# A change to a kernel

A Trainium2 kernel in Tile for eight cores. Each change is traced through the code before it is run; then its result is given, and at the end why.

## The inputs

From the reference program:

~~~python
D_MODEL = 1024
BATCH = 1
SEQ = 512
DEPTH = 2
GRID_W = 64
CTX_LEN = 256
ROPE_THETA = 10000.0
NORM_EPS = 1e-6
SUBLN_EPS = 1e-5
LN_EPS = 1e-5
Q_BLOCK = 128
A_GROUPS = 8
A_WIDTH = D_MODEL // 2
A_GROUP_DIM = A_WIDTH // A_GROUPS
A_CHUNK = 128
B_HEADS = 4
B_HEAD_DIM = 64
B_V_DIM = 2 * B_HEAD_DIM
B_WIDTH = B_HEADS * B_V_DIM
B_QK = B_HEADS * 2 * B_HEAD_DIM
EVEN_IN = 3 * A_WIDTH + 2 * B_QK + 2 * B_WIDTH
EVEN_MIX = A_WIDTH + B_WIDTH
EVEN_SPLITS = (A_WIDTH, 2 * A_WIDTH, 3 * A_WIDTH, 3 * A_WIDTH + B_QK,
               3 * A_WIDTH + 2 * B_QK, 3 * A_WIDTH + 2 * B_QK + B_WIDTH)
C_HEADS = 8
C_NOPE = 128
C_ROPE = 64
C_V = 128
C_Q_RANK = 256
C_KV_RANK = 128
C_WIDTH = C_HEADS * C_V
ODD_IN = C_Q_RANK + C_KV_RANK + C_ROPE + C_WIDTH
ODD_SPLITS = (C_Q_RANK, C_Q_RANK + C_KV_RANK, C_Q_RANK + C_KV_RANK + C_ROPE)
N_EVEN = (DEPTH + 1) // 2
N_ODD = DEPTH // 2
kernel_name = 'hybrid_gmlp_diffattn_mla_prefix_dit'
F32 = jnp.float32
~~~

The reference program's inputs, by name, type and shape, before any split over the cores:

~~~text
x: bfloat16 [1, 512, 1024]
c: bfloat16 [1, 1024]
ctx: bfloat16 [1, 256, 1024]
c_ctx: bfloat16 [1024]
norm_w: bfloat16 [2, 1024]
ada_w: bfloat16 [2, 1024, 3072]
ada_b: bfloat16 [2, 3072]
even_w_in: bfloat16 [1, 1024, 3584]
a_ws: bfloat16 [1, 8, 128, 128]
a_bs: bfloat16 [1, 8, 128]
a_ln_w: bfloat16 [1, 512]
a_ln_b: bfloat16 [1, 512]
b_lq1: bfloat16 [1, 64]
b_lk1: bfloat16 [1, 64]
b_lq2: bfloat16 [1, 64]
b_lk2: bfloat16 [1, 64]
b_subln_w: bfloat16 [1, 128]
even_w_out: bfloat16 [1, 1024, 1024]
odd_w_in: bfloat16 [1, 1024, 1472]
c_q_norm_w: bfloat16 [1, 256]
c_wq_b: bfloat16 [1, 256, 1536]
c_kv_norm_w: bfloat16 [1, 128]
c_wkv_b: bfloat16 [1, 128, 2048]
odd_w_out: bfloat16 [1, 1024, 1024]
final_w: bfloat16 [1024]
~~~

## The kernel

This version passes the check below. Parts that the changes do not touch are left out, as marked.

~~~python
import math
import numpy as np
import concourse.bass as bass
from concourse import mybir
from concourse.libnrt import PhysicalAddress, get_dma_mask_from_physical, logical_to_physical_core_id
BF = mybir.dt.bfloat16
FH = mybir.dt.float16
F32 = mybir.dt.float32
ACT = mybir.ActivationFunctionType
OP = mybir.AluOpType
AX = mybir.AxisListType
GROUPS = [list(range(8))]
CORES = ("core_a", "core_b", "hbm")
PAIRS = ("core_a", "core_b")
P = 128
LAM_INIT = 0.8 - 0.6 * math.exp(-0.3 * 0)
def input_shard_spec():
    return {
        "ada_w": (None, None, CORES),
        "ada_b": (None, CORES),
        "c_wq_b": (None, None, CORES),
        "c_wkv_b": (None, None, CORES),
        "a_ws": (None, PAIRS, None, None),
        "a_bs": (None, PAIRS, None),
        "a_ln_w": (None, PAIRS),
        "a_ln_b": (None, PAIRS),
    }
# ... lines 28 to 33 left out
    def part(fn, neg=False):
        a = np.ones((64, 8))
        b = np.ones((64, 64))
        for d in range(64):
            f = d % 16
            sg = -1.0 if (neg and (d % 32) < 16) else 1.0
            if d < 32:
                a[d] = sg * fn(rows[:, f])
            else:
                b[d] = sg * fn(cols[:, f])
        return a, b
# ... lines 45 to 81 left out
def kernel(tc, ins, outs):
# ... lines 83 to 87 left out
    E = mybir.EngineType
    def after(dma, inst):
        tc.add_manual_dep(dma.ins, inst.ins.name,
                          mybir.DependencyInfo(mybir.DependencyClass.Sync, mybir.DependencyReason.DATA),
                          reason="paced load")
    from contextlib import ExitStack
    with ExitStack() as st:
        sb = st.enter_context(tc.sbuf_pool(name="sb", bufs=1))
        wk = st.enter_context(tc.sbuf_pool(name="wk", bufs=2))
        pbig = st.enter_context(tc.psum_pool(name="pbig", bufs=2))
        pacc = st.enter_context(tc.psum_pool(name="pacc", bufs=2))
        ptr = st.enter_context(tc.psum_pool(name="ptr", bufs=1))
        pts = st.enter_context(tc.psum_pool(name="pts", bufs=1))
        st.enter_context(tc.manual_schedule(engines={E.PE, E.Activation, E.DVE, E.Pool, E.SP}))
        def big(name, shape=(P, 2, 512), dt=F32):
            return pbig.tile(list(shape), dt, name=name, tag="big")
        def acc(name, shape=(P, 512), dt=F32):
            return pacc.tile(list(shape), dt, name=name, tag="acc")
        turn = [0]
        def trp(name, shape, dt=F32):
            n = int(np.prod(shape[1:])) * mybir.dt.size(dt)
            turn[0] ^= 1
            if turn[0] or n > 1536:
                turn[0] = 1
                return ptr.tile(list(shape), dt, name=name, tag="tr")
            return pts.tile(list(shape), dt, name=name, tag="ts")
        dz = sb.tile([P, P], BF, name="dz")
        def warm(n, out):
            for _ in range(n):
                nc.tensor.matmul(out, dz[:], dz[:], start=True, stop=True)
        def tile(name, shape, dt=F32, tag=None):
            return sb.tile(list(shape), dt, name=name, tag=tag or name)
        mm = nc.tensor.matmul
        V, A, G = nc.vector, nc.scalar, nc.gpsimd
        aw = ins["ada_w"]
        ada0 = tile("ada0", [P, 8, 384], BF)
        for i in range(2):
            nc.sync.dma_start(out=ada0[:, 4 * i:4 * i + 4, :], in_=aw[0].rearrange("(p k) c -> p k c", k=8)[:, 4 * i:4 * i + 4, :])
        cmat = tile("cmat", [P, 2 * P], FH)
        cond = tile("cond", [P, 2, 8], BF)
        A.dma_start(out=cond[:, 0, :], in_=ins["c"][0].rearrange("(p k) -> p k", k=8))
        A.dma_start(out=cond[:, 1, :], in_=ins["c_ctx"].rearrange("(p k) -> p k", k=8))
        A.dma_start(out=cmat[:], in_=c_mat[:, 0:2 * P])
# ... lines 131 to 133 left out
        G.dma_start(out=rowsA[0:16, :], in_=ins["norm_w"].rearrange("l (b c) -> (l b) c", c=P))
        G.dma_start(out=rowsA[16:22, :], in_=ins["ada_b"].rearrange("l (b c) -> (l b) c", c=P))
        pid = nc.sync.partition_id()
        half = pid % 2
        hb = pid // 2
# ... lines 139 to 141 left out
        for t in range(2):
            nc.sync.dma_start(out=xt[:, t:t + 1, :], in_=xl_v[:, bass.ds(half, 1), t:t + 1, :].rearrange("p f t d -> p (f t) d"))
        nc.sync.dma_start(out=xt[:, 2:3, :], in_=xc_v[:, bass.ds(half, 1), :])
        wv = ins["even_w_in"][0].rearrange("(k p) (s h c) -> p k s h c", p=P, s=7, h=4)
        SRC = {"au": 0, "av": 1, "az": 2, "q": 3, "k": 4, "bv": 5, "bz": 6}
        W = {}
        def load_seg(nm):
            W[nm] = tile("W_" + nm, [P, 8, P], BF)
            return nc.sync.dma_start(out=W[nm][:], in_=wv[:, :, SRC[nm], bass.ds(hb, 1), :].rearrange("p k h c -> p k (h c)"))
        load_seg("k")
        chalf = tile("chalf", [P, 224])
# ... lines 153 to 174 left out
        def rsqrt_sum(out, ss, eps):
            G.tensor_scalar(out=out, in0=ss, scalar1=eps, scalar2=None, op0=OP.add)
            G.tensor_tensor(out=out, in0=out, in1=mhalf[0:ss.shape[0], 0:ss.shape[-1]], op=OP.pow)
        condf = tile("condf", [P, 2, 8])
        V.tensor_copy(condf[:], cond[:])
        V.tensor_copy(idb[:], idh)
        cth = tile("cth", [P, 2, 8])
        A.activation(out=cth[:], in_=condf[:], func=ACT.Tanh, scale=0.5)
        V.scalar_tensor_tensor(out=condf[:], in0=cth[:], scalar=1.0, in1=condf[:], op0=OP.add, op1=OP.mult)
        sc = tile("sc", [P, 8, 2], FH)
        V.tensor_scalar(out=sc[:], in0=condf[:].rearrange("p c k -> p k c"), scalar1=0.5, scalar2=None, op0=OP.mult)
        kps = ptr.tile([P, 384], F32, name="ps_k", tag="tr")
        warm(40, kps[:, 0:P])
        def ada_mm(w, pool_tile):
            pm = pool_tile[:, 0:6].rearrange("p (a b) -> p a b", a=3)
            for j in range(3):
                for k in range(8):
                    mm(pm[:, j, :], w[:, k, j * P:(j + 1) * P], sc[:, k, :], start=(k == 0), stop=(k == 7))
            return pm
        def ada_mine(pm, layer):
            mine = tile("mine%d" % layer, [P, 3, 2])
            i = V.tensor_tensor(out=mine[:], in0=pm,
                                in1=vcA[:, 16 + 3 * layer:19 + 3 * layer].unsqueeze(2).to_broadcast([P, 3, 2]), op=OP.add)
            return mine, i
        vr = acc("vrA", (P, 22), BF)
        nc.tensor.transpose(vr[:], rowsA[:], idb[0:22, 0:22])
        vcA = tile("vcA", [P, 22])
        V.tensor_copy(vcA[:], vr[:])
        pm0 = ada_mm(ada0, pts.tile([P, 8], F32, name="pm0", tag="ts"))
        mine0, gate0 = ada_mine(pm0, 0)
        ev0 = tile("ev0", [P, 8, 3, 2])
        d = nc.sync.dma_start(out=chalf[:], in_=c_half[bass.ds(half, 1), :, :].rearrange("a p c -> p (a c)"))
        after(d, gate0)
        load_seg("q")
        for i, nm in enumerate(["b_lq1", "b_lk1", "b_lq2", "b_lk2"]):
            nc.sync.dma_start(out=lv[:, i, :], in_=ins[nm][:, :])
        load_seg("av")
        load_seg("au")
# ... lines 213 to 215 left out
        xA = big("xA", (P, 2, 8, P), FH)
        xB = acc("xB", (P, 8, P), FH)
        xp = {0: xA[:, 0], 1: xA[:, 1], 2: xB[:]}
        xh = {}
        def x_sq(t, eng):
            junk = wk.tile([P, 1024], BF, name="junk", tag="junk")
            if eng is A:
                A.activation(out=junk[:], in_=xt[:, t, :], func=ACT.Square, accum_out=ss0[:, t:t + 1])
            else:
                V.scalar_tensor_tensor(out=junk[:], in0=xt[:, t, :], scalar=1.0, in1=xt[:, t, :], op0=OP.mult, op1=OP.mult,
                                       accum_out=ss0[:, t:t + 1])
        def x_h(t):
            xh[t] = wk.tile([P, 1024], FH, name="xh", tag="xh", bufs=3)
            V.tensor_scalar(out=xh[t][:], in0=xt[:, t, :], scalar1=r0[:, t:t + 1], scalar2=32.0, op0=OP.mult, op1=OP.mult)
        def x_tr(t):
            for k in range(8):
                nc.tensor.transpose(xp[t][:, k, :], xh[t][:, k * P:(k + 1) * P], idh)
# ... lines 233 to 255 left out
        G.dma_start(out=rowsB[0:1, :], in_=ins["b_subln_w"][:, :])
        G.dma_start(out=rowsB[1:2, :], in_=ins["a_ln_w"][:, :])
        G.dma_start(out=bs2[:], in_=ins["a_bs"][0])
        G.dma_start(out=sel2[:], in_=c_mat[0:2, 2 * P:3 * P])
        G.dma_start(out=lnb[:], in_=ins["a_ln_b"][:, :].to_broadcast([P, P]))
# ... lines 261 to 263 left out
        V.scalar_tensor_tensor(out=s0[:], in0=m0[:, 8:16, :], scalar=1.0,
                               in1=vcA[:, 0:8].unsqueeze(2).to_broadcast([P, 8, 2]), op0=OP.add, op1=OP.mult)
        xm = tile("xm", [P, 8, 384], FH)
        kT = [tile("kT0", [P, 384], FH), tile("kT1", [P, 384], FH)]
        qT = tile("qT", [P, 384], FH)
        krps = pts.tile([P, 256], F32, name="ps_kr", tag="ts")
        qps = acc("ps_q", (P, 384))
        kcp = big("kcp")
        def k_lat(k):
            mm(kps[:, 0:256], W["k"][:, k, :], xm[:, k, 0:256], start=(k == 0), stop=(k == 7))
        def k_ctx(k):
            mm(kcp[:, 0, 0:P], W["k"][:, k, :], xm[:, k, 256:384], start=(k == 0), stop=(k == 7))
        def k_rot(k):
            mm(krps[:], Wkr[:, k, :], xm[:, k, 0:256], start=(k == 0), stop=(k == 7))
        def q_all(k):
            mm(qps[:], W["q"][:, k, :], xm[:, k, :], start=(k == 0), stop=(k == 7))
        for k in range(8):
            V.tensor_scalar(out=xm[:, k, 0:256].rearrange("p (a b) -> p a b", a=2), in0=xA[:, :, k, :],
                            scalar1=s0[:, k, 0:1], scalar2=m0[:, k, 0:1], op0=OP.mult, op1=OP.add)
            A.activation(out=xm[:, k, 256:384], in_=xB[:, k, :], func=ACT.Identity, scale=s0[:, k, 1:2], bias=m0[:, k, 1:2])
            k_lat(k)
            if k >= 1:
# ... lines 286 to 293 left out
        for k in range(4, 8):
            q_all(k)
        def proj(ps, seg, ks=range(8)):
            for k in ks:
                mm(ps, W[seg][:, k, :], xm[:, k, :], start=(k == 0), stop=(k == 7))
        def rope(t1in, t2in, sn, dst):
            t1 = wk.tile([P, 256], F32, name="t1", tag="t1")
            V.tensor_tensor(out=t1[:], in0=t1in, in1=cosF, op=OP.mult)
            t2 = wk.tile([P, 256], F32, name="t2", tag="t2")
            V.tensor_tensor(out=t2[:], in0=t2in(), in1=sn, op=OP.mult)
            return V.tensor_tensor(out=dst[:, 0:256], in0=t1[:], in1=t2[:], op=OP.add)
        A.copy(kT[0][:, 256:384], kcp[:, 0, 0:P])
        gate_k = rope(kps[:, 0:256], lambda: krps[:], sinF, kT[0][:])
        d = nc.sync.dma_start(out=aws[:], in_=ins["a_ws"][0].rearrange("g p q -> p g q"))
        after(d, gate_k)
        load_seg("az")
        load_seg("bz")
        ada1 = tile("ada1", [P, 8, 384], BF)
        for i in range(2):
            nc.sync.dma_start(out=ada1[:, 4 * i:4 * i + 4, :], in_=aw[1].rearrange("(p k) c -> p k c", k=8)[:, 4 * i:4 * i + 4, :])
        Vt = [tile("Vt0", [P, 3, P], FH), tile("Vt1", [P, 3, P], FH)]
        send = tile("send", [P, 8, 2, 48], BF)
# ... lines 316 to 318 left out
        stall = tile("stall", [P, 8, 6])
        gv = tile("gv", [P, 3, P])
        st_ = tile("st_", [P, 2, 3])
        def send_cols(buf, t):
            return buf[:, 4 * t:4 * t + 4, 0:32] if t < 2 else buf[:, :, 32:48]
        def tok_cols(ap, t):
            return ap.rearrange("p (s j) -> p s j", j=32 if t < 2 else 16)
        sm, es, S0, Ot = {}, {}, {}, {}
        def at_s(t, hfs=(0, 1), ms_=(0, 1)):
            if t not in S0:
                S0[t] = [big("S"), big("S")]
            for m in ms_:
                for hf in hfs:
                    ql = qT[64 * m:64 * m + 64, t * P:(t + 1) * P]
                    lo, hi = (0, 384) if t < 2 else (256, 384)
                    mm(S0[t][m][:, hf, 0:hi - lo], ql, kT[hf][64 * m:64 * m + 64, lo:hi], start=True, stop=True)
        nm8s = {}
        def at_s2():
            S = big("S", (P, 2, 4, P))
            for m in range(2):
                for hf in range(2):
                    mm(S[:, m, hf, :], qT[64 * m:64 * m + 64, 256:384], kT[hf][64 * m:64 * m + 64, 256:384], start=True, stop=True)
            S0[2] = [S[:, m, 0:2, :] for m in range(2)]
            S0["c"] = S
        def at_max2():
            nm = wk.tile([P, 2], F32, name="nm2", tag="nm2")
            V.reduce_max(out=nm[:], in_=S0["c"][:, :, 0:2, :].rearrange("p m h k -> p m (h k)"), axis=AX.X, negate=True)
            nm8 = wk.tile([P, 2], F32, name="nm28", tag="nm28")
            V.tensor_scalar(out=nm8[:], in0=nm[:], scalar1=0.125, scalar2=None, op0=OP.mult)
            for m in range(2):
                nm8s[2, m] = nm8[:, m:m + 1]
        def at_max(t, m):
            n = 384 if t < 2 else 128
            nm = wk.tile([P, 1], F32, name="nm", tag="nm", bufs=4)
            V.reduce_max(out=nm[:], in_=S0[t][m][:, :, 0:n], axis=AX.XY, negate=True)
            nm8 = wk.tile([P, 1], F32, name="nm8", tag="nm8", bufs=4)
            V.tensor_scalar(out=nm8[:], in0=nm[:], scalar1=0.125, scalar2=None, op0=OP.mult)
            nm8s[t, m] = nm8[:]
        def at_exp(t, m):
            n = 384 if t < 2 else 128
            if m == 0:
                sm[t] = wk.tile([P, 2], F32, name="sm", tag="sm")
            e = wk.tile([P, 2, 384], FH, name="e%d" % m, tag="e%d" % m)
            A.activation(out=e[:, :, 0:n], in_=S0[t][m][:, :, 0:n], func=ACT.Exp, scale=0.125, bias=nm8s[t, m],
                         accum_out=sm[t][:, m:m + 1])
            es[t, m] = e
        D0 = {}
        rcs = {}
        def at_rc(t):
            rcs[t] = wk.tile([P, 2], F32, name="rc", tag="rc")
            V.reciprocal(rcs[t][:], sm[t][:])
        def at_diag(t):
            if t not in rcs:
                at_rc(t)
            rc = rcs[t]
            D = wk.tile([P, 2, P], BF, name="D", tag="D")
            V.tensor_scalar(out=D[:, 0, :], in0=idb[:], scalar1=rc[:, 0:1], scalar2=None, op0=OP.mult)
            V.tensor_scalar(out=D[:, 1, :], in0=idb[:], scalar1=rc[:, 1:2], scalar2=nlam[:], op0=OP.mult, op1=OP.mult)
            D0[t] = D
        pTs = {}
        def at_tr(t, ev=(None, None)):
            pTs[t] = wk.tile([P, 2, 3, P], BF, name="pT", tag="pT")
            hn = 3 if t < 2 else 1
            tps0 = [acc("pTp", (P, 3, P)), acc("pTp", (P, 3, P))]
            for hf in range(2):
                for i in range(hn):
                    for m in range(2):
                        mm(tps0[hf][:, i, :], es[t, m][:, hf, i * P:(i + 1) * P], D0[t][:, m, :], start=(m == 0), stop=(m == 1))
            return tps0
        def at_ev(t, tps0, hf, eng):
            hn = 3 if t < 2 else 1
            if eng is A:
                A.copy(pTs[t][:, hf, 0:hn, :], tps0[hf][:, 0:hn, :])
            else:
                V.tensor_copy(pTs[t][:, hf, 0:hn, :], tps0[hf][:, 0:hn, :])
        def at_o(t, O):
            n = 3 if t < 2 else 1
            for hf in range(2):
                for i in range(n):
                    mm(O[:], pTs[t][:, hf, i, :], Vt[hf][:, i if t < 2 else 2, :], start=(hf == 0 and i == 0), stop=(hf == 1 and i == n - 1))
            Ot[t] = O
        def osq(t):
            so = wk.tile([P, 1], F32, name="so", tag="so")
            j2 = wk.tile([P, P], F32, name="j2", tag="j2")
            A.activation(out=j2[:], in_=Ot[t][:], func=ACT.Square, accum_out=so[:])
            ro = wk.tile([P, 1], F32, name="ro", tag="ro")
            rsqrt_sum(ro[:], so[:], 128e-5)
            return ro
        def o_on(t, ro):
            on = wk.tile([P, P], FH, name="on", tag="on")
            A.activation(out=on[:], in_=Ot[t][:], func=ACT.Copy, scale=ro[:])
            return on
        def o_tr(t, on):
            op_ = acc("onT", (P, P), FH)
            nc.tensor.transpose(op_[:], on[:], idh)
            return op_
        def o_send(t, op_):
            return V.scalar_tensor_tensor(out=send_cols(sendB, t), in0=tok_cols(op_[:], t), scalar=wsub[:],
                                          in1=tok_cols(zg[:, t * P:(t + 1) * P], t), op0=OP.mult, op1=OP.mult)
        def expand(name, src, dt=F32, eng=G):
            t = tile(name, [P, 8, 2, 48], dt)
            for f in range(2):
                eng.tensor_copy(t[:, :, f, 0:32], src[:, :, 0:1].to_broadcast([P, 8, 32]))
                eng.tensor_copy(t[:, :, f, 32:48], src[:, :, 1:2].to_broadcast([P, 8, 16]))
            return t[:].rearrange("p k f j -> p k (f j)")
        def pair_send(cc, sem, dst, src):
            for arm in tc.SwitchCoreId([E.Pool], n=256):
                rank = arm.logical % 8
                pa = PhysicalAddress.from_phys(logical_to_physical_core_id(arm.logical - rank + (rank ^ 1), arm.node_id_4), node_id=arm.node_id_4)
                cc.remote_dma(dst, src, remote_sem=sem, pid=pa.pnc, routing_id=pa.rid,
                              dma_engine_mask=get_dma_mask_from_physical(arm.pa.phys, pa.phys))
        xown = tile("xown", [96, 1024], BF)
        xo_l = ins["x"][0].rearrange("(f s j) d -> s f j d", f=2, s=8)
        xo_c = ins["ctx"][0].rearrange("(f s j) d -> s f j d", f=2, s=8)
        Wo = [tile("WoA", [P, 4, 1024], BF), tile("WoB", [P, 4, 1024], BF)]
        wov = ins["even_w_out"][0].rearrange("(k p) c -> p k c", p=P)
        ckr = tile("ckr", [P, 2, 96])
        W1 = tile("W1", [P, 8, 448], BF)
        w1v = ins["odd_w_in"][0].rearrange("(k p) c -> p k c", p=P)
        with tc.collective(replica_groups=GROUPS, shared_outs=[kT[1][:], Vt[1][:], stall[:], ev1[:], rec[:]], sems=5) as cc:
            rk, rv, r, rm, rab = cc.sems
            pair_send(cc, rk, kT[1][:], kT[0][:])
            g0e = expand("g0e", m0[:, 16:24, :], eng=G)
            lp = tile("lp", [1, 2, 64])
            ls = tile("ls", [1, 2])
            le = tile("le", [1, 2])
            nlam1 = tile("nlam1", [1, 1])
            nlam = tile("nlam", [P, 1])
            pre = wk.tile([P, 256], FH, name="pre", tag="pre")
            A.copy(pre[:], qps[:, 0:256])
            A.copy(qT[:, 256:384], qps[:, 256:384])
            ps = acc("ps_av", (P, 3, P))
            prb = big("pr_q")
            pr = prb[:, 0, 0:256]
            for t in range(3):
                for k in range(8):
                    mm(ps[:, t, :], xm[:, k, t * P:(t + 1) * P], W["av"][:, k, :], start=(k == 0), stop=(k == 7))
                    if t == 1 and k == 3:
                        mm(pr, roth, pre[:], start=True, stop=True)
            rope(qps[:, 0:256], lambda: pr, sinF, qT[:])
            V.tensor_tensor(out=lp[:], in0=lv[:, 0:4:2, :], in1=lv[:, 1:4:2, :], op=OP.mult)
            V.reduce_sum(out=ls[:], in_=lp[:], axis=AX.X)
            for t in range(3):
                A.activation(out=gv[:, t, :], in_=ps[:, t, :], func=ACT.Gelu, accum_out=st_[:, 0, t:t + 1])
            ps_au = pts.tile([P, 384], F32, name="ps_au", tag="ts")
            proj(ps_au[:], "au")
            cc.wait_inc(rk, 16, acquire=[kT[1][:]])
            at_s(0)
            at_max(0, 0)
            for t in range(3):
                j2 = wk.tile([P, P], F32, name="j2", tag="j2")
                A.activation(out=j2[:], in_=gv[:, t, :], func=ACT.Square, accum_out=st_[:, 1, t:t + 1])
            gu = tile("gu", [P, 384], FH)
            A.activation(out=gu[:], in_=ps_au[:], func=ACT.Gelu)
            A.preload_act_table_set("exp_and_others")
            inc = cc.remote_dma_broadcast_einops(stall[:], st_[:].rearrange("p a b -> p (a b)"), remote_sem=r, repeat="R p f -> S p R f")
            ps_v = ptr.tile([P, 3, P], F32, name="ps_v", tag="tr")
            for t in range(3):
                for k in range(8):
                    mm(ps_v[:, t, :], xm[:, k, t * P:(t + 1) * P], W["bv"][:, k, :], start=(k == 0), stop=(k == 7))
            at_max(0, 1)
            at_exp(0, 0)
            at_exp(0, 1)
            gate_w = A.activation(out=le[:], in_=ls[:], func=ACT.Exp)
            for i in range(4):
                d = nc.sync.dma_start(out=Wo[i // 2][:, 2 * (i % 2):2 * (i % 2) + 2, :], in_=wov[:, 2 * i:2 * i + 2, :])
                if i == 0:
                    after(d, gate_w)
                    nc.sync.dma_start(out=rowsC[0:2, :], in_=ins["c_q_norm_w"][0].rearrange("(b c) -> b c", c=P))
                    nc.sync.dma_start(out=rowsC[2:3, :], in_=ins["c_kv_norm_w"][:, :])
                    nc.sync.dma_start(out=rowsC[3:11, :], in_=ins["final_w"].rearrange("(b c) -> b c", c=P))
                if i == 2:
                    nc.sync.dma_start(out=cm2[:], in_=c_mat[:, 2 * P:5 * P])
                    for f in range(2):
                        nc.sync.dma_start(out=xown[48 * f:48 * f + 32, :], in_=xo_l[bass.ds(pid, 1), f, :, :].rearrange("s j d -> (s j) d"))
                        nc.sync.dma_start(out=xown[48 * f + 32:48 * f + 48, :], in_=xo_c[bass.ds(pid, 1), f, :, :].rearrange("s j d -> (s j) d"))
            nc.sync.dma_start(out=W1[:, 0:4, :], in_=w1v[:, 0:4, 0:448])
            nc.sync.dma_start(out=ckr[:].rearrange("p a b -> p (a b)"), in_=c_kr[bass.ds(pid, 1), :, :].rearrange("s p c -> p (s c)"))
            gate_v = V.tensor_copy(Vt[0][:], ps_v[:])
            pair_send(cc, rv, Vt[1][:], Vt[0][:])
            ps_az = pts.tile([P, 384], F32, name="ps_az", tag="ts")
            proj(ps_az[:], "az", range(0, 3))
            at_s(1, ms_=(0,))
            lps = acc("lps", (P, 1))
            wsT = tile("wsT", [P, 2, P], BF)
            tp = acc("wstp", (P, 2, P), BF)
            for g in range(2):
                nc.tensor.transpose(tp[:, g, :], aws[:, g, :], idb[:])
            vr = ptr.tile([P, 2], BF, name="vrB", tag="tr")
            nc.tensor.transpose(vr[:], rowsB[:], idb[0:2, 0:2])
            A.copy(wsT[:], tp[:])
            A.copy(vcB[:, 0:2], vr[:])
            proj(ps_az[:], "az", range(3, 5))
            at_s(1, ms_=(1,))
            cps = ptr.tile([P, P], F32, name="cps", tag="tr")
            for g in range(2):
                mm(cps[64 * g:64 * g + 64, :], lnb[:, 64 * g:64 * g + 64], wsT[:, g, :], start=True, stop=False)
                mm(cps[64 * g:64 * g + 64, :], sel2[:, 64 * g:64 * g + 64], bs2[:], start=False, stop=True)
            proj(ps_az[:], "az", range(5, 8))
            at_max(1, 0)
            V.tensor_tensor(out=nlam1[:], in0=le[:, 1:2], in1=le[:, 0:1], op=OP.subtract)
            V.tensor_scalar(out=nlam1[:], in0=nlam1[:], scalar1=-LAM_INIT, scalar2=None, op0=OP.add)
            mm(lps[:], one1[:], nlam1[:], start=True, stop=True)
            at_rc(0)
            at_max(1, 1)
            V.tensor_copy(nlam[:], lps[:])
            at_exp(1, 0)
            at_diag(0)
            Cm = tile("Cm", [P, P])
            A.activation(out=Cm[:], in_=cps[:], func=ACT.Copy, scale=0.5)
            at_exp(1, 1)
            at_s2()
            tp0 = at_tr(0)
            pm1 = ada_mm(ada1, ptr.tile([P, 8], F32, name="pm1", tag="tr"))
            at_ev(0, tp0, 0, A)
            wsub = tile("wsub", [P, 1])
            wln = tile("wln", [P, 1])
            cc.wait_inc(r, inc, acquire=[stall[:]])
            smk = tile("smk", [P, 8, 6])
            G.tensor_tensor(out=smk[:], in0=stall[:], in1=chalf[:, 216:224].unsqueeze(2).to_broadcast([P, 8, 6]), op=OP.mult)
            for n in (4, 2, 1):
                G.tensor_tensor(out=smk[:, 0:n, :], in0=smk[:, 0:n, :], in1=smk[:, n:2 * n, :], op=OP.add)
            mom = tile("mom", [P, 2, 3])
            G.tensor_scalar(out=mom[:].rearrange("p a b -> p (a b)"), in0=smk[:, 0, :], scalar1=1.0 / 512, scalar2=None, op0=OP.mult)
            var = tile("var", [P, 3])
            G.tensor_tensor(out=var[:], in0=mom[:, 0, :], in1=mom[:, 0, :], op=OP.mult)
            G.tensor_tensor(out=var[:], in0=mom[:, 1, :], in1=var[:], op=OP.subtract)
            cc.wait_inc(rv, 16, acquire=[Vt[1][:]])
            at_max2()
            at_diag(1)
            at_ev(0, tp0, 1, V)
            mine1, _ = ada_mine(pm1, 1)
            rln = tile("rln", [P, 3])
            G.tensor_scalar(out=rln[:], in0=var[:], scalar1=0.0, scalar2=1e-5, op0=OP.max, op1=OP.add)
            G.tensor_tensor(out=rln[:], in0=rln[:], in1=mhalf[:, 0:3], op=OP.pow)
            vn = tile("vn", [P, 3, P], FH)
            def vn_t(t, eng):
                eng.tensor_scalar(out=vn[:, t, :], in0=gv[:, t, :], scalar1=mom[:, 0, t:t + 1], scalar2=rln[:, t:t + 1],
                                  op0=OP.subtract, op1=OP.mult)
            vn_t(0, G)
            vn_t(1, G)
            vn_t(2, G)
            im = cc.remote_dma_broadcast_einops(ev1[:], mine1[:], remote_sem=rm, repeat="R p j c -> S p R j c")
            G.tensor_scalar(out=wsub[:], in0=vcB[:, 0:1], scalar1=0.5 * (1.0 - LAM_INIT) * math.sqrt(128.0), scalar2=None, op0=OP.mult)
            G.tensor_scalar(out=wln[:], in0=vcB[:, 1:2], scalar1=0.5, scalar2=None, op0=OP.mult)
            at_exp(2, 0)
            at_exp(2, 1)
            bz_ = big("ps_bz")
            ps_bz = bz_[:, 0, 0:384]
            tp1 = at_tr(1)
            at_diag(2)
            at_ev(1, tp1, 0, A)
            at_ev(1, tp1, 1, V)
            proj(ps_bz, "bz", range(0, 2))
            at_o(0, ptr.tile([P, P], F32, name="O", tag="tr"))
            ro0 = osq(0)
            tp2 = at_tr(2)
            at_ev(2, tp2, 0, A)
            at_ev(2, tp2, 1, A)
            tz = wk.tile([P, 384], F32, name="tz", tag="tz")
            A.activation(out=tz[:], in_=ps_az[:], func=ACT.Tanh, scale=0.5)
            uz = tile("uz", [P, 384], FH)
            V.scalar_tensor_tensor(out=uz[:], in0=tz[:], scalar=1.0, in1=ps_az[:], op0=OP.add, op1=OP.mult)
            proj(ps_bz, "bz", range(2, 4))
            Ob = big("O", (P, P))
            at_o(1, Ob)
            ro1 = osq(1)
            Oc = pts.tile([P, P], F32, name="O", tag="ts")
            at_o(2, Oc)
            ro2 = osq(2)
            on0 = o_on(0, ro0)
            proj(ps_bz, "bz", range(4, 8))
            mx = acc("mx", (P, 3, P))
            for g in range(2):
                for t in range(3):
                    mm(mx[64 * g:64 * g + 64, t, :], vn[:, t, 64 * g:64 * g + 64], wsT[:, g, :], start=True, stop=True)
            V.tensor_tensor(out=uz[:], in0=uz[:], in1=gu[:], op=OP.mult)
            tz = wk.tile([P, 384], F32, name="tz", tag="tz")
            A.activation(out=tz[:], in_=ps_bz, func=ACT.Tanh, scale=0.5)
            ta = tile("ta", [P, 3, P], FH)
            V.scalar_tensor_tensor(out=ta[:], in0=mx[:], scalar=wln[:], in1=Cm[:].unsqueeze(1).to_broadcast([P, 3, P]),
                                   op0=OP.mult, op1=OP.add)
            zg = tile("zg", [P, 384])
            V.scalar_tensor_tensor(out=zg[:], in0=tz[:], scalar=1.0, in1=ps_bz, op0=OP.add, op1=OP.mult)
            wz = big("wz", (P, P))
            V.tensor_tensor(out=sendA[:, :, 0:32], in0=ta[:, 0:2, :].rearrange("p t (s j) -> p (t s) j", j=32),
                            in1=uz[:, 0:256].rearrange("p (s j) -> p s j", j=32), op=OP.mult)
            V.tensor_tensor(out=send_cols(sendA, 2), in0=tok_cols(ta[:, 2, :], 2), in1=tok_cols(uz[:, 256:384], 2), op=OP.mult)
            onT0 = o_tr(0, on0)
            on1 = o_on(1, ro1)
            o_send(0, onT0)
            warm(3, wz[:])
            onT1 = o_tr(1, on1)
            warm(5, wz[:])
            on2 = o_on(2, ro2)
            o_send(1, onT1)
            onT2 = o_tr(2, on2)
            gate_b = o_send(2, onT2)
            iab = cc.remote_dma_broadcast_einops(rec[:].rearrange("p r a j -> p r (a j)"), send[:].rearrange("p s a j -> p s (a j)"),
                                                 remote_sem=rab, rearrange="R p S f -> S p R f")
            m1 = ev1[:].rearrange("p r j c -> p (r j) c")
            xop = ptr.tile([P, 8, 96], BF, name="xop", tag="tr")
            for k in range(8):
                nc.tensor.transpose(xop[:, k, :], xown[:, k * P:(k + 1) * P], idb[0:96, 0:96])
            xoT = tile("xoT", [P, 8, 96], FH)
            A.copy(xoT[:], xop[:])
            vr = pts.tile([P, 11], BF, name="vrC", tag="ts")
            nc.tensor.transpose(vr[:], rowsC[:], idb[0:11, 0:11])
            V.tensor_copy(vcB[:, 2:13], vr[:])
            A.preload_act_table_set("natural_log_exp_and_others")
            cc.wait_inc(rm, im, acquire=[ev1[:]])
            s1 = tile("s1", [P, 8, 2])
            V.scalar_tensor_tensor(out=s1[:], in0=m1[:, 8:16, :], scalar=1.0,
                                   in1=vcA[:, 8:16].unsqueeze(2).to_broadcast([P, 8, 2]), op0=OP.add, op1=OP.mult)
            t1h = tile("t1h", [P, 8, 2], FH)
            V.tensor_copy(t1h[:], m1[:, 0:8, :])
            s1e = expand("s1e", s1[:], FH, eng=V)
            cc.wait_inc(rab, iab, acquire=[rec[:]])
        d = nc.sync.dma_start(out=W1[:, 4:8, :], in_=w1v[:, 4:8, 0:448])
        after(d, gate_b)
        wkv = tile("wkv", [P, 256], BF)
        nc.sync.dma_start(out=wkv[:], in_=ins["c_wkv_b"][0])
        wq = tile("wq", [P, 2, 192], BF)
        nc.sync.dma_start(out=wq[:], in_=ins["c_wq_b"][0].rearrange("(k p) c -> p k c", p=P))
        W1z = tile("W1z", [P, 8, 1024], BF)
        for i in range(3):
            nc.sync.dma_start(out=W1z[:, 3 * i:min(8, 3 * i + 3), :], in_=w1v[:, 3 * i:min(8, 3 * i + 3), 448:1472])
        Hq = [acc("H0", (P, 2, 96)), acc("H1", (P, 2, 96)), big("H2", (P, 2, 96)), big("H3", (P, 2, 96))]
        rv_ = rec[:].rearrange("p (h f) a j -> p h f a j", f=2)
        rA, rB = rv_[:, :, :, 0, :], rv_[:, :, :, 1, :]
        warm(14, Hq[3][:].rearrange("p a b -> p (a b)")[:, 0:P])
        for b in range(8):
            for h in range(4):
                mm(Hq[b // 2][:, b % 2, :].rearrange("p (f j) -> p f j", f=2), Wo[0][:, h, b * P:(b + 1) * P], rA[:, h, :, :], start=(b % 2 == 0 and h == 0), stop=False,
                   skip_group_check=True)
        dn = ptr.tile([P, 4, 2], F32, name="dn", tag="tr")
        h1 = tile("h1", [P, 8, 96], FH)
        hsq = tile("hsq", [P, 8, 96], BF)
        ms = pts.tile([P, 96], F32, name="ms", tag="ts")
        for q in range(4):
            for b in (2 * q, 2 * q + 1):
                for h in range(4):
                    mm(Hq[q][:, b % 2, :].rearrange("p (f j) -> p f j", f=2), Wo[1][:, h, b * P:(b + 1) * P], rB[:, h, :, :], start=False, stop=(h == 3), skip_group_check=True)
        def down(dn, k, mv, first, last):
            for i, (w, n) in enumerate([(W1[:, k, 256:384], P), (W1[:, k, 0:128], P), (W1[:, k, 128:256], P), (W1[:, k, 320:448], P)]):
                mm(dn[0:n, i, :], w, mv, start=(first and i == 0), stop=last, skip_group_check=True)
        for k in range(8):
            down(dn, k, t1h[:, k, :], k == 0, k == 7)
        h1s = tile("h1s", [P, 8, 96], FH)
        dm = acc("dm", (P, 4, 96))
        SL = [slice(2 * q, 2 * q + 2) for q in range(4)]
        def h1_m(q):
            V.tensor_tensor(out=h1[:, SL[q], :], in0=Hq[q][:], in1=g0e[:, SL[q], :], op=OP.mult)
        def h1_a(q, eng):
            eng.tensor_tensor(out=h1[:, SL[q], :], in0=h1[:, SL[q], :], in1=xoT[:, SL[q], :], op=OP.add)
            A.activation(out=hsq[:, SL[q], :], in_=h1[:, SL[q], :], func=ACT.Square)
        def h1_s(q):
            V.tensor_tensor(out=h1s[:, SL[q], :], in0=h1[:, SL[q], :], in1=s1e[:, SL[q], :], op=OP.mult)
        h1_m(0)
        h1_m(1)
        h1_a(0, V)
        h1_m(2)
        h1_s(0)
        h1_a(1, V)
        h1_m(3)
        h1_s(1)
        h1_a(2, V)
        h1_s(2)
        h1_a(3, V)
        h1_s(3)
        for q in range(4):
            for k in (2 * q, 2 * q + 1):
                mm(ms[:], ones[:], hsq[:, k, :], start=(k == 0), stop=(k == 7))
            for k in (2 * q, 2 * q + 1):
                down(dm, k, h1s[:, k, :], k == 0, k == 7)
        dsh = tile("dsh", [P, 4, 2])
        A.copy(dsh[:], dn[:])
        dse = tile("dse", [P, 4, 2, 48], FH)
        for f in range(2):
            for c, lo, hi in ((0, 0, 32), (1, 32, 48)):
                G.tensor_copy(dse[:, :, f, lo:hi], dsh[:, :, c:c + 1].to_broadcast([P, 4, hi - lo]))
        kp = big("kp")
        warm(20, kp[:, 0, 0:P])
        lnv = tile("lnv", [P, 96])
        A.activation(out=lnv[:], in_=ms[:], func=ACT.Ln, scale=1.0 / 1024, bias=eps6[:])
        rs = tile("rs", [P, 96])
        A.activation(out=rs[:], in_=lnv[:], func=ACT.Exp, scale=-0.5)
        tab = tile("tab", [P, 4, 2, 2, 32])
        for f in range(2):
# ... lines 708 to 719 left out
        def dn_mul(i0, i1):
            V.tensor_tensor(out=dnf[:, i0:i1, :], in0=dm[:, i0:i1, :], in1=rs[:].unsqueeze(1).to_broadcast([P, i1 - i0, 96]), op=OP.mult)
        dn_mul(0, 3)
        V.tensor_tensor(out=dnf[:, 0:3, :], in0=dnf[:, 0:3, :], in1=dsef[:, 0:3, :], op=OP.add)
        dsq = tile("dsq", [P, 3, 96], BF)
        A.activation(out=dsq[:], in_=dnf[:, 0:3, :], func=ACT.Square)
        dn_mul(3, 4)
        V.tensor_tensor(out=krh[:], in0=dnf[:, 3, :], in1=dsef[:, 3, :], op=OP.add)
        msd = pts.tile([P, 2, 96], F32, name="msd", tag="ts")
        mm(msd[:, 0, :], ones[:], dsq[:, 0, :], start=True, stop=True)
        for k in range(2):
            mm(msd[:, 1, :], hones[:], dsq[:, 1 + k, :], start=(k == 0), stop=(k == 1))
        krp = acc("krp", (P, 2, 96))
        for d_ in range(2):
            mm(krp[:, d_, :], cm2[:, P + P * d_:2 * P + P * d_], krh[:], start=True, stop=True)
        lnd = tile("lnd", [P, 2, 96])
        A.activation(out=lnd[:], in_=msd[:], func=ACT.Ln, scale=1.0 / 128, bias=eps6[:])
        rd = tile("rd", [P, 2, 96])
        A.activation(out=rd[:], in_=lnd[:], func=ACT.Exp, scale=-0.5)
        skv = tile("skv", [P, 2, 96], FH)
        sq = tile("sq", [P, 2, 2, 32], FH)
        k1t = tile("k1t", [P, 2, 96])
        x1z = tile("x1z", [P, 8, 2, 32], FH)
        V.tensor_tensor(out=x1z[:], in0=h1s[:].rearrange("p k (f j) -> p k f j", f=2)[:, :, :, 0:32],
                        in1=rs[:].rearrange("p (f j) -> p f j", f=2)[:, :, 0:32].unsqueeze(1).to_broadcast([P, 8, 2, 32]), op=OP.mult)
        V.tensor_tensor(out=k1t[:], in0=krp[:], in1=ckr[:], op=OP.mult)
        V.tensor_tensor(out=skv[:, 1, :], in0=k1t[:, 0, :], in1=k1t[:, 1, :], op=OP.add)
        V.scalar_tensor_tensor(out=skv[:, 0, :], in0=dnf[:, 0, :], scalar=vcB[:, 4:5], in1=rd[:, 0, :], op0=OP.mult, op1=OP.mult)
        for k in range(2):
# ... lines 749 to 751 left out
        V.tensor_tensor(out=x1z[:], in0=x1z[:],
                        in1=t1h[:, :, 0:1].unsqueeze(3).to_broadcast([P, 8, 2, 32]), op=OP.add)
        A.preload_act_table_set("exp_and_others")
        Wo1 = tile("Wo1", [P, 8, 1024], BF, "xt")
        wo1v = ins["odd_w_out"][0].rearrange("(k p) c -> p k c", p=P)
        for i in range(4):
            d = nc.sync.dma_start(out=Wo1[:, 2 * i:2 * i + 2, :], in_=wo1v[:, 2 * i:2 * i + 2, :])
            if i == 0:
                after(d, gate_q)
        KV = tile("KV", [P, 2, 8, 96], FH)
        CQ = tile("CQ", [P, 2, 8, 64], FH)
# ... lines 763 to 769 left out
        def z_part(q, pool_tile):
            for b in range(4):
                for k in range(8):
                    mm(pool_tile[:, b, :], W1z[:, k, (4 * q + b) * P:(4 * q + b + 1) * P], x1z[:, k].rearrange("p f j -> p (f j)"),
                       start=(k == 0), stop=(k == 7))
            return pool_tile
        def z_gate(q, z):
            tz1 = wk.tile([P, 4, 64], F32, name="tz1", tag="tz1")
            A.activation(out=tz1[:], in_=z[:], func=ACT.Tanh, scale=0.5)
            return lambda: V.scalar_tensor_tensor(out=zs[:, 4 * q:4 * q + 4, :], in0=tz1[:], scalar=1.0, in1=z[:], op0=OP.add, op1=OP.mult)
        warm(22, kp[:, 0, 0:P])
        z0 = z_part(0, ptr.tile([P, 4, 64], F32, name="Za", tag="tr"))
# ... lines 782 to 791 left out
        plo = pts.tile([P, 2, P], F32, name="ps_lo", tag="ts")
        pq = acc("ps_qn", (P, 384))
        pr = acc("ps_qr", (P, 384))
        for w, lo_, hi_ in ((wq[:, :, 0:P], plo[:, 0, :], None), (wqr[:], plo[:, 1, :], None), (wq[:, :, 0:P], None, pq), (wqr[:], None, pr)):
            for k in range(2):
# ... lines 797 to 800 left out
        vp = [ptr.tile([P, 3, P], F32, name="vp0", tag="tr"), pts.tile([P, 3, P], F32, name="vp1", tag="ts")]
# ... lines 802 to 805 left out
        V.tensor_tensor(out=qr[0][:], in0=plo[:, 1, :], in1=tabf[:, 0:P], op=OP.mult)
# ... lines 807 to 811 left out
        def l1_s(t):
            S1[t] = big("S1")
            a, o = min(t, 1), max(t - 1, 0) * P
            for j in range(2):
                mm(S1[t][:, j, 0:384], qn[a][:, o:o + P], kn[j][:], start=True, stop=False)
                mm(S1[t][:, j, 0:384], qr[a][:, o:o + P], krT[:, 384 * j:384 * j + 384], start=False, stop=True)
        nm1 = {}
        def l1_max(t):
            nm = wk.tile([P, 1], F32, name="nm", tag="nm", bufs=4)
            V.reduce_max(out=nm[:], in_=S1[t][:, :, 0:384], axis=AX.XY, negate=True)
            nm8 = wk.tile([P, 1], F32, name="nm8", tag="nm8", bufs=4)
            V.tensor_scalar(out=nm8[:], in0=nm[:], scalar1=isq, scalar2=None, op0=OP.mult)
            nm1[t] = nm8
        def l1_exp(t):
            e = wk.tile([P, 2, 384], FH, name="e0", tag="e0")
            sm1[t] = wk.tile([P, 1], F32, name="sm1", tag="sm1")
            A.activation(out=e[:], in_=S1[t][:, :, 0:384], func=ACT.Exp, scale=isq, bias=nm1[t][:], accum_out=sm1[t][:])
            e1[t] = e
        D1, p1 = {}, {}
        def l1_diag(t):
            rc = wk.tile([P, 1], F32, name="rc1", tag="rc1")
            V.reciprocal(rc[:], sm1[t][:])
            D1[t] = wk.tile([P, P], FH, name="D1", tag="D1")
            V.tensor_scalar(out=D1[t][:], in0=idh, scalar1=rc[:], scalar2=None, op0=OP.mult)
        tps = {}
        def l1_tr(t):
            if t == 2:
                tb = big("pTb")
                tps[t] = [tb[:, hf, 0:384].rearrange("p (a b) -> p a b", a=3) for hf in range(2)]
            else:
                tps[t] = [acc("pTp", (P, 3, P))[:], acc("pTp", (P, 3, P))[:]]
            p1[t] = wk.tile([P, 2, 3, P], FH, name="p1", tag="p1")
            for hf in range(2):
                for i in range(3):
                    mm(tps[t][hf][:, i, :], e1[t][:, hf, i * P:(i + 1) * P], D1[t][:], start=True, stop=True)
        def l1_ev(t, hf, eng):
            if eng is A:
                A.copy(p1[t][:, hf], tps[t][hf])
            else:
                V.tensor_copy(p1[t][:, hf], tps[t][hf])
        def l1_o(t):
            O = ptr.tile([P, P], F32, name="O1", tag="tr")
            for j in range(6):
                mm(O[:], V1[:, j, :], p1[t][:, j // 3, j % 3, :], start=(j == 0), stop=(j == 5))
            A.copy(sO[:, 2 * t:2 * t + 2, :].rearrange("p s j -> p (s j)"), O[:])
# ... lines 857 to 861 left out
        V.tensor_tensor(out=qr[1][:], in0=pr[:], in1=tabf[:, P:512], op=OP.mult)
# ... lines 863 to 890 left out
        z1 = z_part(1, pts.tile([P, 4, 64], F32, name="Zb", tag="ts"))
# ... lines 892 to 901 left out
        with tc.collective(replica_groups=GROUPS, shared_outs=[rO[:]], sems=1) as cc:
            (r,) = cc.sems
            inc = cc.remote_dma_broadcast_einops(rO[:], sO[:], remote_sem=r, rearrange="R p S f -> S p R f")
            H2 = [acc("H2a", (P, 2, 64)), acc("H2b", (P, 2, 64)), ptr.tile([P, 2, 64], F32, name="H2c", tag="tr"),
                  pts.tile([P, 2, 64], F32, name="H2d", tag="ts")]
# ... lines 907 to 922 left out
        def h2_m(q):
            sl = slice(2 * q, 2 * q + 2)
            V.tensor_tensor(out=h2[:, sl, :], in0=H2[q][:], in1=m1[:, 16 + 2 * q:18 + 2 * q, 0:1].to_broadcast([P, 2, 64]), op=OP.mult)
        def h2_a(q):
            sl = slice(2 * q, 2 * q + 2)
            V.tensor_tensor(out=h2[:, sl, :].rearrange("p k (f j) -> p k f j", f=2), in0=h2[:, sl, :].rearrange("p k (f j) -> p k f j", f=2),
                            in1=h1l[:, sl, :, 0:32], op=OP.add)
            A.activation(out=h2sq[:, sl, :], in_=h2[:, sl, :], func=ACT.Square)
        def h2_w(q, eng):
            for b in (2 * q, 2 * q + 1):
                if eng is A:
                    A.activation(out=hf_[:, b, :], in_=h2[:, b, :], func=ACT.Copy, scale=vcB[:, 5 + b:6 + b])
                else:
                    eng.tensor_scalar(out=hf_[:, b, :], in0=h2[:, b, :], scalar1=vcB[:, 5 + b:6 + b], scalar2=None, op0=OP.mult)
        def h2_tr(q):
            for b in (2 * q, 2 * q + 1):
                nc.tensor.transpose(fT[b // 4][0:64, (b % 4) * P:(b % 4 + 1) * P], hf_[:, b, :], idb[:])
# ... lines 940 to 950 left out
        h2_w(3, V)
        ss2p = acc("ss2p", (P, P))
        warm(14, ss2p[:])
        for q in range(3):
# ... lines 955 to 958 left out
        ln2 = tile("ln2", [64, 1])
        A.activation(out=ln2[:], in_=ss2p[0:64, 0:1], func=ACT.Ln, scale=1.0 / 1024, bias=eps6[0:64, :])
        r2 = tile("r2", [64, 1])
        A.activation(out=r2[:], in_=ln2[:], func=ACT.Exp, scale=-0.5)
        foh = [tile("fo0", [64, 512], BF), tile("fo1", [64, 512], BF)]
        for q in range(2):
            A.activation(out=foh[q][:, 0:256], in_=fT[q][0:64, 0:256], func=ACT.Copy, scale=r2[:])
            V.tensor_scalar(out=foh[q][:, 256:512], in0=fT[q][0:64, 256:512], scalar1=r2[:], scalar2=None, op0=OP.mult)
        ov = outs[0][0].rearrange("(f s j) d -> f j s d", f=2, s=8)
        for q in range(2):
            nc.sync.dma_start(out=ov[0, :, 0, 512 * q:512 * q + 512], in_=foh[q][0:32, :])
            A.dma_start(out=ov[1, :, 0, 512 * q:512 * q + 512], in_=foh[q][32:64, :])
        with tc.collective(replica_groups=GROUPS, shared_outs=[fall[0][:], fall[1][:]], sems=2) as cc:
# ... lines 972 to 974 left out
            for q in range(2):
# ... lines 976 to 985 left out
                for f in range(2):
                    A.dma_start(out=ov[f, :, 1:8, 512 * q:512 * q + 512], in_=fall[q][32 * f:32 * f + 32, 1:8, :]) if f else \
                        nc.sync.dma_start(out=ov[f, :, 1:8, 512 * q:512 * q + 512], in_=fall[q][32 * f:32 * f + 32, 1:8, :])
~~~

## The check

Each version is built for the chip and then run in the instruction-level simulator with its race detector on. The run must end, and the outputs must be finite and agree with the reference within bounds. A version can fail by a data race, a semaphore race, a deadlock, NaN or inf, wrong values, a read of memory that it has not written, or a refusal by the build. The simulator fills memory that was never written with NaN and refuses most reads of bytes that still belong to an earlier tile. Tile gives a tile its slot at its first write; tiles of one tag take their slots in the order in which the code first writes them, while other ready work may be reordered; a deadlock over slots is found when the kernel is built.

## Change 1, to the kernel above

~~~diff
--- before.py
+++ after.py
@@ -492,14 +492,12 @@
                     for f in range(2):
                         nc.sync.dma_start(out=xown[48 * f:48 * f + 32, :], in_=xo_l[bass.ds(pid, 1), f, :, :].rearrange("s j d -> (s j) d"))
                         nc.sync.dma_start(out=xown[48 * f + 32:48 * f + 48, :], in_=xo_c[bass.ds(pid, 1), f, :, :].rearrange("s j d -> (s j) d"))
-            nc.sync.dma_start(out=W1[:, 0:4, :], in_=w1v[:, 0:4, 0:448])
             nc.sync.dma_start(out=ckr[:].rearrange("p a b -> p (a b)"), in_=c_kr[bass.ds(pid, 1), :, :].rearrange("s p c -> p (s c)"))
             gate_v = V.tensor_copy(Vt[0][:], ps_v[:])
             pair_send(cc, rv, Vt[1][:], Vt[0][:])
             ps_az = pts.tile([P, 384], F32, name="ps_az", tag="ts")
             proj(ps_az[:], "az", range(0, 3))
             at_s(1, ms_=(0,))
-            lps = acc("lps", (P, 1))
             wsT = tile("wsT", [P, 2, P], BF)
             tp = acc("wstp", (P, 2, P), BF)
             for g in range(2):
@@ -514,11 +512,16 @@
             for g in range(2):
                 mm(cps[64 * g:64 * g + 64, :], lnb[:, 64 * g:64 * g + 64], wsT[:, g, :], start=True, stop=False)
                 mm(cps[64 * g:64 * g + 64, :], sel2[:, 64 * g:64 * g + 64], bs2[:], start=False, stop=True)
-            proj(ps_az[:], "az", range(5, 8))
+            wsub = tile("wsub", [P, 1])
+            wln = tile("wln", [P, 1])
+            pm1 = ada_mm(ada1, acc("pm1", (P, 8)))
+            lps = acc("lps", (P, 1))
+            proj(ps_az[:], "az", range(5, 7))
             at_max(1, 0)
             V.tensor_tensor(out=nlam1[:], in0=le[:, 1:2], in1=le[:, 0:1], op=OP.subtract)
             V.tensor_scalar(out=nlam1[:], in0=nlam1[:], scalar1=-LAM_INIT, scalar2=None, op0=OP.add)
             mm(lps[:], one1[:], nlam1[:], start=True, stop=True)
+            proj(ps_az[:], "az", range(7, 8))
             at_rc(0)
             at_max(1, 1)
             V.tensor_copy(nlam[:], lps[:])
@@ -527,12 +530,10 @@
             Cm = tile("Cm", [P, P])
             A.activation(out=Cm[:], in_=cps[:], func=ACT.Copy, scale=0.5)
             at_exp(1, 1)
+            tza = wk.tile([P, 384], F32, name="tz", tag="tz")
+            A.activation(out=tza[:], in_=ps_az[:], func=ACT.Tanh, scale=0.5)
             at_s2()
             tp0 = at_tr(0)
-            pm1 = ada_mm(ada1, ptr.tile([P, 8], F32, name="pm1", tag="tr"))
-            at_ev(0, tp0, 0, A)
-            wsub = tile("wsub", [P, 1])
-            wln = tile("wln", [P, 1])
             cc.wait_inc(r, inc, acquire=[stall[:]])
             smk = tile("smk", [P, 8, 6])
             G.tensor_tensor(out=smk[:], in0=stall[:], in1=chalf[:, 216:224].unsqueeze(2).to_broadcast([P, 8, 6]), op=OP.mult)
@@ -544,20 +545,14 @@
             G.tensor_tensor(out=var[:], in0=mom[:, 0, :], in1=mom[:, 0, :], op=OP.mult)
             G.tensor_tensor(out=var[:], in0=mom[:, 1, :], in1=var[:], op=OP.subtract)
             cc.wait_inc(rv, 16, acquire=[Vt[1][:]])
+            at_ev(0, tp0, 0, A)
+            mine1, _ = ada_mine(pm1, 1)
+            at_diag(1)
             at_max2()
-            at_diag(1)
             at_ev(0, tp0, 1, V)
-            mine1, _ = ada_mine(pm1, 1)
             rln = tile("rln", [P, 3])
             G.tensor_scalar(out=rln[:], in0=var[:], scalar1=0.0, scalar2=1e-5, op0=OP.max, op1=OP.add)
             G.tensor_tensor(out=rln[:], in0=rln[:], in1=mhalf[:, 0:3], op=OP.pow)
-            vn = tile("vn", [P, 3, P], FH)
-            def vn_t(t, eng):
-                eng.tensor_scalar(out=vn[:, t, :], in0=gv[:, t, :], scalar1=mom[:, 0, t:t + 1], scalar2=rln[:, t:t + 1],
-                                  op0=OP.subtract, op1=OP.mult)
-            vn_t(0, G)
-            vn_t(1, G)
-            vn_t(2, G)
             im = cc.remote_dma_broadcast_einops(ev1[:], mine1[:], remote_sem=rm, repeat="R p j c -> S p R j c")
             G.tensor_scalar(out=wsub[:], in0=vcB[:, 0:1], scalar1=0.5 * (1.0 - LAM_INIT) * math.sqrt(128.0), scalar2=None, op0=OP.mult)
             G.tensor_scalar(out=wln[:], in0=vcB[:, 1:2], scalar1=0.5, scalar2=None, op0=OP.mult)
@@ -566,32 +561,38 @@
             bz_ = big("ps_bz")
             ps_bz = bz_[:, 0, 0:384]
             tp1 = at_tr(1)
-            at_diag(2)
             at_ev(1, tp1, 0, A)
             at_ev(1, tp1, 1, V)
-            proj(ps_bz, "bz", range(0, 2))
+            at_diag(2)
             at_o(0, ptr.tile([P, P], F32, name="O", tag="tr"))
             ro0 = osq(0)
+            proj(ps_bz, "bz", range(0, 3))
             tp2 = at_tr(2)
             at_ev(2, tp2, 0, A)
             at_ev(2, tp2, 1, A)
-            tz = wk.tile([P, 384], F32, name="tz", tag="tz")
-            A.activation(out=tz[:], in_=ps_az[:], func=ACT.Tanh, scale=0.5)
             uz = tile("uz", [P, 384], FH)
-            V.scalar_tensor_tensor(out=uz[:], in0=tz[:], scalar=1.0, in1=ps_az[:], op0=OP.add, op1=OP.mult)
-            proj(ps_bz, "bz", range(2, 4))
+            V.scalar_tensor_tensor(out=uz[:], in0=tza[:], scalar=1.0, in1=ps_az[:], op0=OP.add, op1=OP.mult)
             Ob = big("O", (P, P))
             at_o(1, Ob)
             ro1 = osq(1)
+            proj(ps_bz, "bz", range(3, 4))
             Oc = pts.tile([P, P], F32, name="O", tag="ts")
             at_o(2, Oc)
             ro2 = osq(2)
+            vn = tile("vn", [P, 3, P], FH)
+            def vn_t(t, eng):
+                eng.tensor_scalar(out=vn[:, t, :], in0=gv[:, t, :], scalar1=mom[:, 0, t:t + 1], scalar2=rln[:, t:t + 1],
+                                  op0=OP.subtract, op1=OP.mult)
+            vn_t(0, V)
+            vn_t(1, V)
+            vn_t(2, V)
             on0 = o_on(0, ro0)
-            proj(ps_bz, "bz", range(4, 8))
+            proj(ps_bz, "bz", range(4, 6))
             mx = acc("mx", (P, 3, P))
             for g in range(2):
                 for t in range(3):
                     mm(mx[64 * g:64 * g + 64, t, :], vn[:, t, 64 * g:64 * g + 64], wsT[:, g, :], start=True, stop=True)
+            proj(ps_bz, "bz", range(6, 8))
             V.tensor_tensor(out=uz[:], in0=uz[:], in1=gu[:], op=OP.mult)
             tz = wk.tile([P, 384], F32, name="tz", tag="tz")
             A.activation(out=tz[:], in_=ps_bz, func=ACT.Tanh, scale=0.5)
@@ -634,8 +635,9 @@
             V.tensor_copy(t1h[:], m1[:, 0:8, :])
             s1e = expand("s1e", s1[:], FH, eng=V)
             cc.wait_inc(rab, iab, acquire=[rec[:]])
-        d = nc.sync.dma_start(out=W1[:, 4:8, :], in_=w1v[:, 4:8, 0:448])
+        d = nc.sync.dma_start(out=W1[:, 0:4, :], in_=w1v[:, 0:4, 0:448])
         after(d, gate_b)
+        nc.sync.dma_start(out=W1[:, 4:8, :], in_=w1v[:, 4:8, 0:448])
         wkv = tile("wkv", [P, 256], BF)
         nc.sync.dma_start(out=wkv[:], in_=ins["c_wkv_b"][0])
         wq = tile("wq", [P, 2, 192], BF)
~~~

### Trace

**Step 1, the hunks in order.**
a. The load of `W1[:, 0:4, :]` leaves the collective's SP stream, and `lps = acc(...)` is declared later.
b. `wsub` and `wln` are declared earlier. `pm1` moves from tag "tr" to tag "acc" and is written after `cps`. The "az" projection splits into 5–6, then the `lps` matmul, then 7.
c. `tza` (tag "tz") takes the first tanh of `ps_az`, after `at_exp(1, 1)`.
d. `at_ev(0, tp0, 0, A)` now follows both waits. `mine1` precedes `at_diag(1)` and `at_max2()`. The `vn` block leaves Pool.
e. `at_diag(2)` moves behind the evacuations of `tp1`. "bz" is cut 0–2, 3, 4–5, 6–7. `vn` is computed on V before `on0`.
f. `W1[:, 0:4]` is loaded after `gate_b`, followed by `W1[:, 4:8]`.

**Step 2, slots of "acc" (bufs=2).** The order of first writes is `ps_q`, `ps_av`, `wstp`, `pm1`, `lps`, `pTp`, `pTp`. Call the slots 0 and 1.
- `ps_q` has 0 and `ps_av` has 1.
- `wstp` takes the first slot to come free. `ps_q` is last read by V in `rope(qps[:, 0:256], ...)`, and `ps_av` by A's Gelu loop. Both stand earlier in the code and wait on no later PE work.
- `pm1` takes the other slot.
- `lps` is first written by `mm(lps[:], one1[:], nlam1[:], ...)` and needs `wstp` gone. Its reader is `A.copy(wsT[:], tp[:])`, ahead of it.
- The first `pTp` takes `lps`'s slot after `V.tensor_copy(nlam[:], lps[:])`.
- The second `pTp` needs a free slot: `pm1`'s, or the first `pTp`'s once `at_ev(0, tp0, 0, A)` has read it. The only reader of `pm1` is `mine1, _ = ada_mine(pm1, 1)`, which stands after `tp0 = at_tr(0)` in the code.

So PE can stop in `at_tr(0)` at `hf=1` until an instruction written later, on V or A, has run. This is the place to examine for a cycle.

**Step 3, can `mine1` run while PE is held?** V's entries just before it are `at_max(1, 0)`, the two `nlam1` operations, `at_rc(0)`, `at_max(1, 1)`, the `nlam` copy and `at_diag(0)`. The maxima read `S0[1]`, written by `at_s(1, ...)` ahead of `at_tr(0)`. The copy needs `lps`, also ahead on PE. `at_rc(0)` needs `sm[0]` from A's `at_exp(0, *)`. No V entry between `at_diag(0)` and `mine1` reads `tp0`, because `at_ev(0, tp0, 0, A)` is on A, and the V evacuation `at_ev(0, tp0, 1, V)` comes after `mine1`. `mine1` reads `pm1` and `vcA`, both finished. V therefore reaches it, the slot frees, and PE goes on. Had the V evacuation stood in front of `mine1`, only A's copy of the first `pTp` could have freed a slot; the printed order does not depend on that copy. If slots rotate and the first `pTp` wants `pm1`'s slot, the same argument holds.

**Step 4, the waits between.** `cc.wait_inc(r, inc, ...)` and `cc.wait_inc(rv, 16, ...)` precede `mine1` in the code. Could one need work held behind PE? The `r` broadcast depends on `st_` from A. The `rv` send depends on `gate_v`, a V copy of `ps_v`. Both are issued before `at_tr(0)` on every core. Even if the waits held all engines, the increments would arrive without `mine1`. The `rm` broadcast follows `mine1` and is waited for much later.

**Step 5, the lps/az interleave.** The `lps` matmul waits on V for `nlam1`, which follows `at_max(1, 0)`. That needs `S0[1][0]`, written before on PE. `le` comes from `gate_w` on A, earlier. "az" runs 0–2, 3–4, 5–6, 7: eight trips, start at 0 and stop at 7. `ps_az` sits in its own "ts" bank, so `first_mm` of `pm1` or `lps` clears no bits there, since the Trainium skill's PSUM page bounds the zero region to one bank.

**Step 6, `tza`.** It reads `ps_az` after k=7, which PE issues before `at_s2()`. A reaches it before it must evacuate `tp0`, and what PE needs from A for k=7, such as the earlier exponentials and `A.copy(wsT[:], tp[:])`, stands ahead of it on A. Tanh is in `exp_and_others` according to the skill's ScalarE page, so the preloaded set serves. Tag "tz" has two slots, for `tza` and the later `tz`. `uz` reads `tza[:]`, the right name, and `Oc` (tag "ts") waits for that V read of `ps_az`, which stands ahead.

**Step 7, `pm1` in "acc".** Shape `(P, 8)` gives `pool_tile[:, 0:6]`, two-dimensional as before. Three sequential groups share a bank, each completed before the next start. `ada1` was loaded on SP before the loads gated by `gate_w`. In "tr", `cps` is now followed directly by `O`, which waits for the `Cm` read on A, issued earlier.

**Step 8, tiles around t=1 and t=2.**
- `tp1` needs both `tp0` slots: hf 0 is freed by A, hf 1 by V after `at_diag(1)` and `at_max2()`. Those need `sm[1]` and S2, both earlier.
- S2 takes a "big" slot after `at_exp(1, 0)`; `ps_bz` takes the next after `at_exp(1, 1)`; `Ob` after `at_exp(2, *)`.
- "D" has two slots: D2 needs D0 freed by `at_tr(0)`. V runs `at_ev(1, tp1, 1, V)`, then `at_diag(2)`, and PE's `at_tr(2)` follows. `at_ev` 1 needs only `at_tr(1)`.
- "pT" has two: `pTs[2]` is first written in `at_ev(2, tp2, 0, A)`, needing `at_o(0)` done. PE has `at_o(0)` before `at_tr(2)`.
- `e0`/`e1` for t=2 need `at_tr(0)` to end, which step 3 secured.

**Step 9, "bz".** Cuts 0–2, 3, 4–5, 6–7 cover eight indices once. Between them PE writes `pTp`, `O` and `mx`, all in other banks. The tanh on A and `zg` on V come after k=7.

**Step 10, `vn` on V.** `out` is FH in SBUF, `in0` F32, and the scalars `mom` and `rln` share one dtype, F32, as VectorE requires of two pointer scalars to share one. Pool writes them before V's read; Pool's earlier waits are r, rv and, for the `im` broadcast, `mine1`, which V has passed. `mx` on PE reads `vn` after V's writes and needs a `tp2` slot, freed by A. `wsub` and `wln` are still written by Pool before their V readers.

**Step 11, W1.** Both halves are written before the first `down(dn, k, ...)`. `after(d, gate_b)` names a V instruction that depends on neither half. The first reader follows in the code and carries the data dependency.

**Step 12, weighing.** The riskiest access is the second `pTp` taking `pm1`'s slot, with its release written later in the code. `mine1` standing ahead of `at_ev(0, tp0, 1, V)` closes it, provided that other engines' ready work goes on past a blocked PE write, as Tile's rule allows. No race, wrong bank or unset read was found. The forecast is a pass, with a slot deadlock as the main residual risk.

Verdict before the run: it passes the check (chance of passing: 77 in 100).

### Result

The version passed the check.

## Why change 1 passed

A near version read memory that it had not written, or went out of bounds:

~~~text
concourse.bass_interp.WorkerFailure: Worker process crashed during simulation: 1 (exit code 1), 2 (exit code 1), 3 (exit code 1), 4 (exit code 1), 5 (exit code 1), 6 (exit code 1), 7 (exit code 1), 8 (exit code 1)
Worker 1 raised RuntimeError: Attempt to read data for sbuf tensor pT_1174 (id: 107) accessed memory that's uninitialized
(The other workers' errors are in this exception's `raised`, and on stderr.)
~~~

From that version to this one:

~~~diff
--- before.py
+++ after.py
@@ -546,4 +546,5 @@
             G.tensor_tensor(out=var[:], in0=mom[:, 1, :], in1=var[:], op=OP.subtract)
             cc.wait_inc(rv, 16, acquire=[Vt[1][:]])
+            at_ev(0, tp0, 0, A)
             mine1, _ = ada_mine(pm1, 1)
             at_diag(1)
~~~

The riskiest edit is the move of `at_ev(0, tp0, 0, A)`: change 1 deletes it after `at_tr(0)` and puts it back after `cc.wait_inc(rv, 16, acquire=[Vt[1][:]])`. It is the only writer of `pTs[0][:, 0, 0:3, :]`; `at_ev(0, tp0, 1, V)` fills only the `hf=1` half. `at_o(0, ...)` reads all six blocks, and its first matmul (`hf=0`, `i=0`) reads `pTs[0][:, 0, 0, :]`.

The near version differs only in lacking that line. Its run stopped with `pT_1174` "uninitialized". The message does not name t, but only t=0 then has a half without a writer: t=1 and t=2 keep both evacuations.

The deciding rule is the stated check: memory never written must as a rule not be read. It comes from the checker and the message.

The new place adds no wait. These two `cc.wait_inc`, without `block_collective=True`, execute nothing; they delay accesses to the buffers in `acquire=`, here `stall` and `Vt[1]`, which the copy does not touch. The line also frees the first `pTp` slot.

The other risk, a slot deadlock as the second `pTp` takes `pm1`'s slot, does not arise: `ada_mine(pm1, 1)` precedes `at_ev(0, tp0, 1, V)` on V, and A's copy frees the first `pTp` slot as well.

On a chip. No chip run of this version is shown, and a pass in the simulator leaves that open.

The trace in hindsight. Step 3, on the slot of `pm1`, decided the forecast, and the pass settles that doubt about a build deadlock. No step checked that each half of `pT` has a writer: step 1 notes the moved `at_ev(0, tp0, 0, A)`, step 8 follows only the slots, and step 12 says "unset read" was not found without that test. False: step 10, "Pool's earlier waits are r, rv and, for the `im` broadcast, `mine1`". Here the `rv` wait binds accesses to `Vt[1]`, which Pool's computations do not touch, and `rln` is written before the `im` broadcast, so of these three only the `r` count stands ahead of `mom` and `rln`. Step 4's "Even if the waits held all engines" was a hedge on an unknown rule; by default they hold none.

To carry over. When a change moves a copy that fills one part of a tile, confirm that it is put back, and match every slice the later matmuls read to a writer still in the code.
